# A change to a kernel

A Trainium2 kernel in Tile. Each change is traced through the code before it is run; then its result is given, and at the end why.

## The inputs

From the reference program:

~~~python
D_MODEL = 1024
BATCH = 1
SEQ = 1024
DEPTH = 1
CHUNK = 64
N_META = 16
Q_BLOCK = 128
N_PAD = Q_BLOCK - N_META
PREFIX = N_PAD + N_META
MIX_WIDTH = D_MODEL
RET_HEADS = 4
RET_DV = (MIX_WIDTH // 2) // RET_HEADS
RET_DK = RET_DV // 2
FOX_HEADS = 8
FOX_DH = (MIX_WIDTH // 2) // FOX_HEADS
D_FF = 2816
CONV_W = 3
ROPE_BASE = 10000.0
EPS = 1e-6
NEG = -1e30
RET_QK = RET_HEADS * RET_DK
RET_V = RET_HEADS * RET_DV
FOX_W = FOX_HEADS * FOX_DH
SPLIT_POINTS = (RET_QK, 2 * RET_QK, 2 * RET_QK + RET_V, 2 * RET_QK + 2 * RET_V,
                2 * RET_QK + 2 * RET_V + FOX_W, 2 * RET_QK + 2 * RET_V + 2 * FOX_W,
                2 * RET_QK + 2 * RET_V + 3 * FOX_W)
IN_WIDTH = 2 * RET_QK + 2 * RET_V + 3 * FOX_W + FOX_HEADS
kernel_name = "hymba_retention_fox_convffn_block"
_drawn_inputs = setup_inputs
def setup_inputs(seed: int = 0) -> dict:
    key = jax.random.key(seed)
    ks = jax.random.split(key, 13)
    f32 = jnp.float32
    return {
        "x": jax.random.normal(ks[0], (BATCH, SEQ, D_MODEL), f32),
        "meta_tokens": jax.random.normal(ks[1], (N_META, D_MODEL), f32),
        "attn_norm_g": 1.0 + 0.02 * jax.random.normal(ks[2], (DEPTH, D_MODEL), f32),
        "w_in": jax.random.normal(ks[3], (DEPTH, D_MODEL, IN_WIDTH), f32) * D_MODEL ** -0.5,
        "fox_forget_b": jax.random.uniform(ks[4], (DEPTH, FOX_HEADS), f32, 1.0, 5.0),
        "ret_norm_g": 1.0 + 0.02 * jax.random.normal(ks[5], (DEPTH, RET_V), f32),
        "w_out": jax.random.normal(ks[6], (DEPTH, MIX_WIDTH, D_MODEL), f32) * MIX_WIDTH ** -0.5,
        "ffn_norm_g": 1.0 + 0.02 * jax.random.normal(ks[7], (DEPTH, D_MODEL), f32),
        "w_up": jax.random.normal(ks[8], (DEPTH, D_MODEL, 2 * D_FF), f32) * D_MODEL ** -0.5,
        "conv_w": jax.random.normal(ks[9], (DEPTH, CONV_W, D_FF), f32) * CONV_W ** -0.5,
        "conv_b": 0.02 * jax.random.normal(ks[10], (DEPTH, D_FF), f32),
        "w_down": jax.random.normal(ks[11], (DEPTH, D_FF, D_MODEL), f32) * D_FF ** -0.5,
        "final_norm_g": 1.0 + 0.02 * jax.random.normal(ks[12], (D_MODEL,), f32),
    }
def setup_inputs(seed=0):
    import zlib
    import numpy as np
    out = dict(_drawn_inputs(seed))
    spreads = {}
    factors = {'attn_norm_g': 2.919,
     'ret_norm_g': 6.514,
     'ffn_norm_g': 4.136,
     'conv_b': 6.086,
     'final_norm_g': 2.891}
    for name, (base, spread) in spreads.items():
        noise = np.random.default_rng([zlib.crc32(name.encode()), seed]).standard_normal(out[name].shape)
        drawn = base * np.exp(spread * noise) if base else spread * noise
        out[name] = __import__('jax').numpy.asarray(drawn.astype(out[name].dtype))
    for name, factor in factors.items():
        out[name] = (out[name] * factor).astype(out[name].dtype)
    return out
~~~

## The kernel

This version passes the check below. Parts that the changes do not touch are left out, as marked.

~~~python
from contextlib import ExitStack, nullcontext
import numpy as np
import concourse.bass as bass
import concourse.tile as tile
from concourse import mybir
from concourse.bass import bass_isa
from concourse._compat import with_exitstack
F32 = mybir.dt.float32
F32R = mybir.dt.float32r
AF = mybir.ActivationFunctionType
ALU = mybir.AluOpType
PSUM = bass.MemoryType.PSUM
DRAM = bass.MemoryType.DRAM
P = 128
NM = 16
NF = 1024
NT = NM + NF
Q0 = 14
NQ = NT - Q0
KT = 8
# ... lines 21 to 31 left out
S_CW, S_CB, S_FB, S_END = 28, 94, 116, 124
# ... lines 33 to 50 left out
RV = 3
# ... lines 52 to 54 left out
NA = 6
NB_ = 0
RB = 2
# ... lines 58 to 72 left out
def tile_hymba_block(ctx, tc, xt, xn, wrv0, wrv1, wft, wout, wup, wdn, small, cst, rope, dtab, out):
    nc = tc.nc
    act, dve, pool, pe, sp = nc.scalar, nc.vector, nc.gpsimd, nc.tensor, nc.sync
    def f(t):
        return t.bitcast(F32)
    def mk(es, name, bufs=1, **kw):
        return es.enter_context(tc.tile_pool(name=name, bufs=bufs, reuse_waits="tile", **kw))
# ... lines 80 to 86 left out
    mix_d = [dr.tile([P, NQ], F32, name=f"mix{k}") for k in range(KT)]
    def bank(pl):
        n = names[id(pl)]
        return pl.tile([P, 512], F32, tag=n, name=n)
# ... lines 91 to 94 left out
    epsc = cp.tile([P, 1], F32, name="epsc")
# ... lines 96 to 100 left out
    def split(hi, lo, src, eng_lo):
        act.copy(hi, src)
        eng_lo.tensor_tensor(lo, src, f(hi), op=ALU.subtract)
    def rstd(d, n, src, scale, pl):
        pc, fc = (104, 10) if n == NT else (114, 9)
        ps = bank(pl)
        for c in range(fc):
            pe.matmul(ps[:pc, c:c + 1], lhsT=src[:, c::fc], rhs=ones, start=True, stop=True)
        r = cp.tile([P, 10], F32, tag="rst", name="rst", bufs=2)
        act.activation(r[:pc, :fc], ps[:pc, :fc], AF.Sqrt, bias=epsc[:pc], scale=scale)
        dve.reciprocal(r[:pc, :fc], r[:pc, :fc])
        sp.dma_start(d.rearrange("o (p c) -> (o p) c", c=fc), r[:pc, :fc])
    sp_ = mk(ctx, "st", 2)
    wa = ExitStack()
    xp = mk(wa, "xp")
    def xbuf(ci, name):
        return xp.tile([P, KT * 272 if ci == 0 else 2 * NQ], F32R, tag="x0" if ci == 0 else "xc", name=name,
                       bufs=2 if ci == 0 else 6)
    xc = [[xbuf(ci, f"x{e}{ci}")[:, :KT * (b - a)].rearrange("p (k n) -> p k n", k=KT) for e in "hl"]
          for ci, (a, b) in enumerate(zip(XG, XG[1:]))]
    def X(e, k, a, n):
        ci = max(i for i in range(4) if XG[i] <= a)
        return xc[ci][e][:, k, a - XG[ci]:a - XG[ci] + n]
# ... lines 124 to 128 left out
    def stage(nm, dt=F32):
        return sp_.tile([P, NT], dt, tag="st", name=nm)
    def load_ft(name, eng_lo, after=None):
        off = FX[name]
        hs, ls = [], []
        for half in range(2):
            raw = wf.tile([P, 512], F32, tag="raw", name="f_raw", bufs=RB)
            with tc.issue_after(after.ins) if after is not None else nullcontext():
                sp.dma_start(raw, wft[:, off + half * 512:off + (half + 1) * 512])
            h = wg.tile([P, 4, P], F32R, tag="fh", name="f_hi")
            l = wg.tile([P, 4, P], F32R, tag="fl", name="f_lo")
            split(h, l, raw.rearrange("p (a b) -> p a b", b=P), eng_lo)
            hs.append(h)
            ls.append(l)
        return hs, ls
    def proj_t(unit, chunks, t0):
        hs, ls = unit
        pss = []
        for a, n in chunks:
            pss.append(bank(pj)[:, :n])
# ... lines 149 to 153 left out
            yield pss[-1], (a, n)
# ... lines 155 to 160 left out
    def load_rv(p, wr, pool_, k):
        w = RVW[p]
        raw = pool_.tile([P, 520], F32, tag="raw", name="rv_raw", bufs=RV)
        sp.dma_start(raw[:, :w], (wrv0, wrv1)[p][:, k * w:(k + 1) * w])
        h = wr.tile([P, 520], F32R, tag="rh", name="rv_hi", bufs=8)
        l = wr.tile([P, 520], F32R, tag="rl", name="rv_lo", bufs=8)
        split(h[:, :w], l[:, :w], raw[:, :w], (dve if RVE == "dve" or (RVE == "mix" and k % 2) else pool) if p == 0 else (dve, pool)[W1[k]])
        return h, l
    def forget_gates(bb, z):
        n = 9 * NH_F
        zf = z.rearrange("p a b -> p (a b)")
        t1, t2, t3, t4 = [bb.tile([P, n], F32, tag=f"fg{i}", name=f"fg{i}") for i in range(4)]
        dve.scalar_tensor_tensor(t1, zf, -1.0, zf, op0=ALU.mult, op1=ALU.max)
        act.activation(t1, t1, AF.Exp, scale=-1.0)
        dve.tensor_scalar(t2, t1, 1.0, None, op0=ALU.add)
        dve.tensor_scalar(t3, t2, -1.0, None, op0=ALU.add)
        dve.tensor_scalar(t4, t3, 0.0, None, op0=ALU.is_equal)
        act.activation(t2, t2, AF.Ln)
        dve.tensor_tensor(t2, t2, t4, op=ALU.add)
        dve.tensor_tensor(t3, t3, t4, op=ALU.add)
        dve.reciprocal(t3, t3)
        dve.tensor_tensor(t1, t1, t3, op=ALU.mult)
        dve.tensor_tensor(t1, t1, t2, op=ALU.mult)
        dve.tensor_scalar(t2, zf, 0.0, None, op0=ALU.min)
        dve.tensor_tensor(t2, t2, t1, op=ALU.subtract)
        tri = bb.tile([P, 2 * P], F32, tag="tri", name="tri")
        sp.dma_start(tri, cst[:, P:3 * P])
        ps = bank(pq)
        pe.matmul(ps[:, :n], lhsT=tri[:, :P], rhs=t2, start=True, stop=True)
        pe.matmul(ps[:, n:2 * n], lhsT=tri[:, P:], rhs=t2, start=True, stop=True)
# ... lines 191 to 194 left out
        for j in range(1, 8):
            c = slice(NH_F * j, NH_F * (j + 1))
            dve.tensor_tensor(cp_[:, c], cp_[:, c], cp_[:, NH_F * (j - 1):NH_F * j], op=ALU.add)
        dve.tensor_tensor(cs[:, NH_F:], cs[:, NH_F:], cp_[:, :n - NH_F], op=ALU.subtract)
        pst = bank(pq)
# ... lines 200 to 209 left out
    def head_sum(h, rs_, sq, c_):
        pool.partition_all_reduce(rs_, sq, P, bass_isa.ReduceOp.add)
        sp.dma_start(ro_d[h][:, c_], rs_[0:1, :])
    def head_rstd(h):
# ... lines 214 to 216 left out
        act.activation(r[:114, :9], r[:114, :9], AF.Sqrt, bias=epsc[:114], scale=1.0 / P)
        dve.reciprocal(r[:114, :9], r[:114, :9])
        sp.dma_start(ro2, r[:114, :9])
    def retention(p, wt, ps_first):
        rw = RVW[p] - 256
        ots = [gp.tile([P, NQ], F32, tag="g", name="ot") for _ in range(2)]
        dts = []
        for s in range(2):
            dt = bk.tile([P, 514], F32, tag="dt", name="dt", bufs=2)
            sp.dma_start(dt, dtab[2 * p + s])
            dts.append(dt)
        rss = [bb.tile([P, P], F32, tag="rs", name="rs", bufs=2) for _ in range(2)]
# ... lines 229 to 233 left out
        for b in range(4):
# ... lines 235 to 241 left out
            for j in js:
# ... lines 243 to 247 left out
                else:
                    ps = bank(pj)
# ... lines 250 to 253 left out
                if p == 0:
                    dve.scalar_tensor_tensor(z[:r, j, :], ps[:r, 256:264], rj[:r, j:j + 1], sm[:r, S_FB:S_FB + 8],
                                             op0=ALU.mult, op1=ALU.add)
                cw = tb[:r, 0:128].rearrange("p (a c) -> p a c", c=32)
                sw = tb[:r, 128:384].rearrange("p (a b c) -> p a b c", b=2, c=32)
                t1 = bk.tile([P, 4, 2, 32], F32, tag="rt1", name="rt1", bufs=2)
                t2 = bk.tile([P, 4, 2, 32], F32, tag="rt2", name="rt2", bufs=2)
                dve.tensor_tensor(t1[:r], y[:r], cw.unsqueeze(2).to_broadcast([r, 4, 2, 32]), op=ALU.mult)
                dve.tensor_tensor(t2[:r, :, 0, :], y[:r, :, 1, :], sw[:, :, 0, :], op=ALU.mult)
                dve.tensor_tensor(t2[:r, :, 1, :], y[:r, :, 0, :], sw[:, :, 1, :], op=ALU.mult)
                dve.tensor_tensor(t1[:r], t1[:r], t2[:r], op=ALU.add)
                y4 = t1.rearrange("p a b c -> p a (b c)")
# ... lines 266 to 275 left out
            for nm in ("ka", "qa", "ql", "kb", "qb"):
# ... lines 277 to 282 left out
                ps = bank(pq)
# ... lines 284 to 294 left out
            for j in js:
# ... lines 296 to 298 left out
                else:
                    ps = bank(pj)
# ... lines 301 to 309 left out
            for s in range(2):
# ... lines 311 to 315 left out
                for (j, q_) in keys:
                    t0, r = TT[j]
                    n = g1 - q_
                    ps = bank(pq)
# ... lines 320 to 327 left out
                    split(sh[:r, :n], sl[:r, :n], sf[:r, :n], pool)
                    shs.append(sh)
                    sls.append(sl)
                po = bank(pv)
# ... lines 332 to 346 left out
                if b < 3:
                    pu = bank(pv)
# ... lines 349 to 356 left out
                    if b == 0:
                        dve.tensor_tensor(R[hs_], pu[hs_, 0:P], tmp[hs_], op=ALU.add)
                    else:
                        g256 = float((1.0 - 2.0 ** (-5 - h)) ** 256)
                        dve.scalar_tensor_tensor(R[hs_], R[hs_], g256, pu[hs_, 0:P], op0=ALU.mult, op1=ALU.add)
                        dve.tensor_tensor(R[hs_], R[hs_], tmp[hs_], op=ALU.add)
                    dve.tensor_tensor(R[hs_], R[hs_], pu[hs_, P:256], op=ALU.add)
# ... lines 364 to 369 left out
        def fin():
            for s in range(2):
                h = 2 * p + s
                sq = bb.tile([P, NQ], F32, tag="rsq", name="rsq") if p == 0 else stage("rsq")[:, :NQ]
                act.activation(sq, ots[s], AF.Square)
                if p == 1:
                    sqs.append(sq)
                    sp.dma_start(mix_d[h], ots[s])
                else:
                    for hf in range(2):
                        c_ = slice(hf * NQ // 2, (hf + 1) * NQ // 2)
                        rs_ = bb.tile([P, NQ // 2], F32, tag="rss", name="rss")
                        head_sum(h, rs_, sq[:, c_], c_)
# ... lines 383 to 392 left out
    sp.dma_start(sm, small)
    pool.memset(ones, 1.0)
    pool.memset(epsc, EPS)
    warm = cp.tile([P, 1], F32, name="warm")
    act.activation(warm, ones, AF.Sqrt)
# ... lines 398 to 404 left out
    for _ in range(WARM):
        pe.matmul(bank(pv), lhsT=zt[:, 0:P], rhs=zt[:, P:], start=True, stop=True)
# ... lines 407 to 412 left out
    ps_first = ([bank(pj) for _ in range(3)], [bank(pq) for _ in range(3)])
    def load_x(k, gi):
# ... lines 415 to 417 left out
        lx.append(sp.dma_start(xs, xt[:, k * NT + c0:k * NT + c1]))
        if gi == 0:
            wt0.append(load_rv(0, wr, xsp, k))
        g = sm[:, S_AG + k:S_AG + k + 1]
        act.activation(xc[gi][0][:, k, :], xs, AF.Copy, scale=g)
        dve.scalar_tensor_tensor(xc[gi][1][:, k, :], xs, g, f(xc[gi][0])[:, k, :], op0=ALU.mult, op1=ALU.subtract)
    def rt_cols(gi):
        tiles = TT[XT[gi]:XT[gi + 1]]
        n = len(tiles)
        r_ = rts[gi][:, XT[gi]:XT[gi] + n]
        for i, (t0, r) in enumerate(tiles):
            xr = xsp.tile([P, 1024], F32, tag="xr", name="xr", bufs=2)
            lx.append(sp.dma_start(xr[:r], xn[t0:t0 + r, :]))
            act.activation(xr[:r], xr[:r], AF.Square, accum_out=r_[:r, i:i + 1])
        act.activation(r_, r_, AF.Sqrt, bias=epsc, scale=1.0 / 1024)
# ... lines 433 to 447 left out
    mk_ = stage("mk")
# ... lines 449 to 452 left out
    ro_d = [dr.tile([1, NQ], F32, name=f"ro{h}") for h in range(4)]
    def norms():
# ... lines 455 to 457 left out
        ps = bank(pv)
# ... lines 459 to 466 left out
    mixg_d = [dr.tile([P, NQ], F32, name=f"mixg{h}") for h in range(7)]
    def gate(h, gt, o, late=False):
# ... lines 469 to 471 left out
        if late:
            sp.dma_start(o, ro_d[h].to_broadcast([P, NQ]))
# ... lines 474 to 477 left out
    def scale_rows(k):
        raw, rc = stage("sraw")[:, :NQ], stage("src")[:, :NQ]
        sp.dma_start(raw, mix_d[k])
        sp.dma_start(rc, ro_d[k].to_broadcast([P, NQ]))
        pool.tensor_tensor(raw, raw, rc, op=ALU.mult)
        sp.dma_start(mixg_d[k], raw)
    EARLY = 6
    units_w = ["fq0", "fk0", "fv0", "fq1", "fk1", "fv1", "rg2", "fq2", "fk2", "fv2", "rg3", "fq3", "fk3", "fv3"] + [f"wo{d}" for d in range(KT)]
    raws, wts, qst, kst = {}, {}, {}, {}
    def w_dma(u):
        if u < len(units_w):
            nm = units_w[u]
            src = wout[int(nm[2])] if nm[:2] == "wo" else wft[:, FX[nm]:FX[nm] + KT * P]
            raws[u] = []
            for hf in range(2):
                n = (NA - 4) * P if nm[:2] == "wo" and int(nm[2]) < EARLY and hf else 512
                raw = wf.tile([P, 512], F32, tag="raw", name="f_raw", bufs=RB)
                sp.dma_start(raw[:, :n], src[:, hf * 512:hf * 512 + n])
                raws[u].append((raw, n // P))
    gate(0, stage("gate")[:, :NQ], ots[0])
    fin()
    wt1 = [load_rv(1, wr, bb, k) for k in range(KT)]
    gate(1, stage("gate")[:, :NQ], ots[1])
# ... lines 501 to 537 left out
    rs_d = [dr.tile([1, NQ], F32, name=f"rs{i}") for i in range(2)]
    md = [dr.tile([2, 9 * P], F32, name=f"md{i}") for i in range(2)]
    def w_split(u):
        if u < len(units_w):
            wts[u] = []
            for raw, n in raws.pop(u):
                h = wg.tile([P, 4, P], F32R, tag="fh", name="f_hi")
                l = wg.tile([P, 4, P], F32R, tag="fl", name="f_lo")
                split(h[:, :n], l[:, :n], raw.rearrange("p (a b) -> p a b", b=P)[:, :n], dve)
                wts[u].append((h, l))
    def v_tiles(vst, p, g0, g1):
        T = bank(pT)
# ... lines 550 to 552 left out
        for a, b, r in ((g0, min(g1, 8), P), (8, g1, NT - 8 * P)):
            if a < b:
                src = T[:r, (a - g0) * P:(b - g0) * P].rearrange("p (j s e) -> p j s e", s=2, e=64)
                hi, lo = vaH[p % 2][:r, a:b, 0::2, :], vaL[p % 2][:r, a:b, 0::2, :]
                act.copy(hi, src)
                dve.tensor_tensor(lo, src, f(hi), op=ALU.subtract)
    def gate_tail(h, gt):
        o = stage("aux")[:, :NQ]
        act.activation(gt, gt, AF.Silu)
        sp.dma_start(o, ro_d[h].to_broadcast([P, NQ]))
# ... lines 563 to 571 left out
    def dense():
        late, c = [], 0
        def add(*x):
# ... lines 575 to 578 left out
        def tick():
            nonlocal c
            c += 1
            if late and c >= late[0][0]:
                late.pop(0)[1]()
                c = 0
        for u, nm in enumerate(units_w):
            kind, i_ = nm[:2], int(nm[2])
            if kind == "wo":
# ... lines 588 to 594 left out
            else:
                st = stage("vst" if kind == "fv" else "gate")
                st = st[:, :NQ] if kind == "rg" else st
            for ci, (a, n) in enumerate(chunks):
                ps = bank(pj)
                for k in range(KT):
                    w_h, w_l = (t[:, k % 4, :] for t in wts[u][k // 4])
                    for i, (w_, e) in enumerate(((w_h, 0), (w_h, 1), (w_l, 0))):
                        pe.matmul(ps[:, :n], lhsT=w_, rhs=X(e, k, t0 + a, n),
                                  start=(k == 0 and i == 0), stop=(k == KT - 1 and i == 2))
                        yield 120
# ... lines 606 to 613 left out
                if kind == "fv":
                    add((16, lambda st=st, i_=i_, g=VT[ci]: v_tiles(st, i_, *g)))
                if nm == "fv3":
                    for k in (2 * ci, 2 * ci + 1):
                        mt[k] = xbuf(ci, f"m{k}")[:, :2 * NQ].rearrange("p (i n) -> p i n", i=2)
                        if k < NA:
                            load_m(k, mt[k])
                    if ci in (1, 2):
                        add(*[(8, lambda k=k: split_m(k)) for k in (2 * ci - 2, 2 * ci - 1)])
            if kind == "rg":
                add(*[(14, g) for g in gate_tail(i_, st)])
        for _, g in late:
            yield 400
            g()
        wb_done[0] = True
        yield from fill(units_w.index("wo0"))
# ... lines 630 to 651 left out
    def max_step(h, j):
# ... lines 653 to 656 left out
        for ci, a in enumerate(range(0, w, 512)):
            n = min(512, w - a)
            last = a + n == w
            ps = bank(pS)
# ... lines 661 to 672 left out
    def max_rows(h, m2):
        s = h % 2
        T = bank(pT)
# ... lines 676 to 682 left out
    def head_units(h):
        us = []
        for ci, (qs, qn) in enumerate(CHUNKS):
            cur, w = [], 0
            for i, (t0, r) in enumerate(KTILES):
# ... lines 688 to 691 left out
                if w + n > 512:
                    us.append((h, ci, cur))
                    cur, w = [], 0
                cur.append((i, q0, n, w))
                w += n
            us.append((h, ci, cur))
        return us
    units = [u for h in range(NH_F) for u in head_units(h)]
    NU = len(units) // NH_F
    pt, po_ = {}, {}
    def part_s(t):
        h, ci, parts = units[t]
        s = h % 2
        ps = bank(pS)
# ... lines 706 to 708 left out
        for (i, q0, n, off) in parts:
# ... lines 710 to 719 left out
            else:
                spans.append([r, off, off + n])
# ... lines 722 to 731 left out
    def part_v(t):
# ... lines 733 to 735 left out
        P2 = pt.pop(t)[0]
        last_u = t + 1 == len(units) or units[t + 1][:2] != (h, ci)
        if (h, ci) not in po_:
            po_[h, ci] = bank(pO)
# ... lines 740 to 751 left out
        if h not in o_t:
            o_t[h] = fp.tile([P, NQ], F32, tag="o", name="o", bufs=2)
# ... lines 754 to 768 left out
    def norm1(h):
# ... lines 770 to 773 left out
        rc = stage("rc")[:, :NQ] if wA[0] is None else wA[0].tile([P, NQ], F32, tag="rc", name="rc", bufs=1)
        sp.dma_start(rc[HS[s]], rs_d[s].to_broadcast([64, NQ]))
        o_t[h] = (o, rc)
    def norm2(h):
        p, s = divmod(h, 2)
        h_ = HS[s]
        o, rc = o_t.pop(h)
# ... lines 781 to 786 left out
    def load_m(k, m):
        raw = f(m)[:, 1, :]
        with tc.issue_after(dup[0].ins):
            sp.dma_start(raw, mixg_d[k])
    def split_m(k):
        m = mt[k]
        split(m[:, 0, :], m[:, 1, :], f(m)[:, 1, :], dve)
    hres = [dr.tile([P, NQ], F32, name=f"hres{d}") for d in range(EARLY)]
    hst = {}
    def h_load(d):
        if d < EARLY:
            hst[d] = stage("hst")[:, :NQ] if wA[0] is None else wA[0].tile([P, NQ], F32, tag="hst", name="hst", bufs=3)
            sp.dma_start(hst[d], xt[:, d * NT + Q0:(d + 1) * NT])
    def fill(u0):
        pss = {}
        def part(d, ci, ks, first, stop):
            if first:
                pss[ci] = bank(pj)
            ps, (a, n) = pss[ci], CH_Q[ci]
            for k in ks:
                w_h, w_l = (t[:, k % 4, :] for t in wts[u0 + d][k // 4])
                for i, (w_, hl) in enumerate(((w_h, 0), (w_h, 1), (w_l, 0))):
                    pe.matmul(ps[:, :n], lhsT=w_, rhs=mt[k][:, hl, a:a + n],
                              start=(first and k == ks[0] and i == 0), stop=(stop and k == ks[-1] and i == 2))
                    yield 160
            if stop:
                dve.tensor_tensor(hst[d][:, a:a + n], ps[:, :n], hst[d][:, a:a + n], op=ALU.add)
        h_load(0)
        w_dma(u0 + 1)
        for d in range(EARLY):
            h_load(d + 1)
            if d == 0:
                yield from part(d, 0, range(4), True, False)
                yield from part(d, 1, range(4), True, False)
                split_m(4)
                split_m(5)
                yield from part(d, 0, range(4, 6), False, True)
                yield from part(d, 1, range(4, 6), False, True)
            else:
                yield from part(d, 0, range(6), True, True)
                w_split(u0 + d + 1)
                w_dma(u0 + d + 2)
                yield from part(d, 1, range(6), True, True)
# ... lines 830 to 832 left out
            yield from part(d, 2, range(6), True, True)
            sp.dma_start(hres[d], hst[d])
        w_split(u0 + EARLY + 1)
# ... lines 836 to 841 left out
    def run(upto):
        while done[0] < upto:
            c = next(dn, 0)
# ... lines 845 to 849 left out
    F = EARLY * 9 * NA * 160
# ... lines 851 to 858 left out
    with tc.manual_schedule(engines=ENG):
        for s_ in range(2):
            rs_ = fp.tile([P, NQ], F32, tag="o", name="rss", bufs=2)
            head_sum(2 + s_, rs_, sqs[s_], slice(0, NQ))
# ... lines 863 to 879 left out
        for t in range(len(units) + LAG):
            h, at = divmod(t, NU)
            if h < 7:
                want = GOAL[h] + (GOAL[h + 1] - GOAL[h]) * (at + 1) // NU
# ... lines 884 to 886 left out
            if h == 6 and at == 4:
                fqs.close()
                wA[0] = mk(fqs, "wA", side="right")
            if h == 6 and at == 4:
                m7 += [mt[7][:, 0, :], mt[7][:, 1, :]]
            if h == 6 and at == 12:
                load_m(6, mt[6])
            if h == 7 and at == 4:
# ... lines 895 to 899 left out
            if 0 < h and at == 6:
                norm1(h - 1)
            if 0 < h and at == 10:
                norm2(h - 1)
            if t < len(units):
                if h < 7:
                    if at == 0 and h > 0:
                        prep_q(h + 1)
                    if at == 1 and h > 0:
                        prep_k(h + 1)
                    for j in range(9):
                        if SPLIT[j] == at:
                            max_step(h + 1, j)
                    if at == SPLIT[8]:
                        m2 = max_end(h + 1)
                    if at == SPLIT[8] + 1:
                        max_rows(h + 1, m2)
            run(want)
            if t - LAG >= 0:
                part_v(t - LAG)
        run(1 << 50)
    fqs.close()
    fa.close()
    ef.close()
    pa, pb, pc, px = (mk(ctx, n, 2, space=PSUM) for n in ("psa", "psb", "psc", "psx"))
    names.update({id(pa): "psa", id(pb): "psb", id(pc): "psc", id(px): "psx"})
    PAIR = ((0, 514, 258, 2), (514, 512, 256, 0))
    ORD = (6, 7, 0, 1, 2, 3, 4, 5)
    SEQ = (("A11", "B11"), ("S2", "T2"), ("A12", "B21"), ("S3", "T3"), ("S1", "T1"), ("A22", "T4"), ("S4", "B22"))
    CK = (KT - NA) * P
    KH = NFT // 2
    bo, ho, hz = (ExitStack() for _ in range(3))
    b0 = mk(bo, "b0", side="right")
    h1 = mk(ho, "h1", side="right")
    wo = mk(ho, "wo", side="right")
    h0 = mk(hz, "h0", side="right")
    Hp = [(h0, h1)[p].tile([P, KT, PAIR[p][1]], F32, name=f"Hp{p}") for p in range(2)]
    hsave = [dr.tile([P, NQ], F32, name=f"hs{d}") for d in range(KT)]
    ops = [{}, {}]
    def b_tile(p, nm):
        if p == 0:
            ops[p][nm] = b0.tile([P, 2, 4, 258 if nm in ("B11", "B21") else 256], F32R, name=f"B0{nm}")
        else:
            n = 256
            t = xp.tile([P, KT * 272], F32R, tag="x0", name=f"B1{nm}", bufs=2) if nm == "B11" else \
# ... lines 945 to 959 stand in the diff
        pss = [bank((pa, pb)[di % 2]) for _ in ch]
        k0 = NA if d < EARLY else 0
        for k in range(k0, KT):
            if d < EARLY:
                w_h, w_l = (w_[:, (k - NA) * P:(k - NA + 1) * P] for w_ in w)
            else:
                w_h, w_l = (w_[:, k % 4, :] for w_ in w[k // 4])
            for i, (w_, hl) in enumerate(((w_h, 0), (w_h, 1), (w_l, 0))):
                for ps, (a, n) in zip(pss, ch):
                    pe.matmul(ps[:, :n], lhsT=w_, rhs=mt[k][:, hl, c0 + a:c0 + a + n],
                              start=(k == k0 and i == 0), stop=(k == KT - 1 and i == 2))
            if k == KT // 2:
                yield None
        yield pss, ch
    accs = [None, None]
    def rest_h(p, d, r):
        c0, cw, _, _ = PAIR[p]
        for ps, (a, n) in zip(*r):
            hsl = Hp[p][:, d, a:a + n]
            dve.tensor_tensor(hsl, ps[:, :n], hsl, op=ALU.add)
        sp.dma_start(hsave[d][:, c0:c0 + cw], Hp[p][:, d, :])
        if d == ORD[0]:
# ... lines 982 to 990 stand in the diff
        ps = bank(px)
        m = len(starts)
        for j, s_ in enumerate(starts):
            pe.matmul(ps[:, j:j + 1], lhsT=accs[p][:, s_:s_ + P], rhs=ones, start=True, stop=True)
        r = wo.tile([P, 5], F32, tag="fr", name="fr", bufs=2)[:, :m]
        act.activation(r, ps[:, :m], AF.Sqrt, bias=epsc, scale=1.0 / 1024)
        dve.reciprocal(r, r)
        dgs = []
        for j in range(m):
            dgs.append(wo.tile([P, P], F32, tag="dg", name="dg", bufs=3))
            dve.tensor_scalar(dgs[-1], idf, r[:, j:j + 1], None, op0=ALU.mult)
            if j == 2:
                yield
        pr = bank(px)
        for j in range(m):
            o_ = pr[:, j * P:(j + 1) * P] if j < 4 else ps[:, P:2 * P]
            pe.matmul(o_, lhsT=on, rhs=dgs[j], start=True, stop=True)
        yield [(pr, 0, 512)] + ([(ps[:, 2 * P - 2:2 * P], 512, 2)] if p == 0 else [])
    def build(p, prs):
        c0, cw, n, off = PAIR[p]
        H_ = Hp[p]
        c2 = cw - 256
        def hn(d):
            if d == 0 and p == 0:
                h2 = H_[:, :, 512:514]
                dve.tensor_tensor(h2, h2, sm[:, S_FG:S_FG + KT].unsqueeze(2).broadcast_to([P, KT, 2]), op=ALU.mult)
                dve.tensor_tensor(h2, h2, prs[1][0].unsqueeze(1).broadcast_to([P, KT, 2]), op=ALU.mult)
            h = H_[:, d, :512]
            dve.scalar_tensor_tensor(h, h, sm[:, S_FG + d:S_FG + d + 1], prs[0][0], op0=ALU.mult, op1=ALU.mult)
        def hi(t, src):
            act.copy(t[:, 0], src)
        def lo(t, src, eng):
            eng.tensor_tensor(t[:, 1], src, f(t[:, 0]), op=ALU.subtract)
        half = lambda i, c, w=256: H_[:, 4 * i:4 * i + 4, c:c + w]
        B11, B12, B21, B22 = (half(i, c) for i in range(2) for c in (off, c2))
        def raw(nm, i, c, w):
            t = b_tile(p, nm)
            src = half(i, c, w)
            hi(t, src)
            lo(t, src, pool)
        def tsub(nm, x, y):
            v = stage(nm)[:, :1024].rearrange("p (k n) -> p k n", k=4)
            dve.tensor_tensor(v, x, y, op=ALU.subtract)
            return v
# ... lines 1035 to 1041 stand in the diff
        for d in range(2, 4):
            hn(d)
# ... lines 1044 to 1065 stand in the diff
    raws = {}
    def raw_load(ft, pl):
        raws[ft] = [pl.tile([P, 2, 512], F32, tag="uraw", name="u_raw", bufs=2) for _ in range(2)]
        for hf in range(2):
            sp.dma_start(raws[ft][hf].rearrange("p a b -> p (a b)"), wup[ft, :, hf * 1024:(hf + 1) * 1024])
    srcs, units_u, first = {}, {}, {}
    def sums(ft, nm):
        r0, r1 = raws[ft]
        A = {"A11": r0[:, 0], "A21": r0[:, 1], "A12": r1[:, 0], "A22": r1[:, 1]}
        s_ = srcs.setdefault(ft, dict(A))
        t = Wr.tile([P, 512], F32, tag=nm, name=nm)
        x, y, o = {"S1": ("A21", "A22", ALU.add), "S2": ("S1", "A11", ALU.subtract),
                   "S3": ("A11", "A21", ALU.subtract), "S4": ("A12", "S2", ALU.subtract)}[nm]
        pool.tensor_tensor(t, s_[x], s_[y], op=o)
        s_[nm] = t
    def split_u(t, src, eng):
        act.copy(t[:, 0], src)
        eng.tensor_tensor(t[:, 1], src, f(t[:, 0]), op=ALU.subtract)
    def unit(ft, i):
        nm = SEQ[i][0]
        if (ft, i) in first:
            t = first[ft, i]
        else:
            t = Wu.tile([P, 2, 512], F32R, tag="unit", name="unit", bufs=5)
        split_u(t, srcs[ft][nm], dve)
        units_u[ft, i] = t
    BK = {}
    def prod(ft, i, p):
        nm = SEQ[i][1]
        n = 258 if p == 0 and i in (0, 2) else 256
        key = (ft, p, "ababcbc"[i])
        new = i in (0, 1, 4)
        if new:
            BK[key] = bank({"a": pa, "b": pb, "c": pc}[key[2]])
        ps = BK[key]
        w, o = units_u[ft, i], ops[p][nm]
        for k in range(4):
            for j, (wi, hl) in enumerate(((0, 0), (0, 1), (1, 0))):
                pe.matmul(ps[:, :n], lhsT=w[:, wi, k * P:(k + 1) * P], rhs=o[:, hl, k, :],
                          start=(new and k == 0 and j == 0), stop=(k == 3 and j == 2), skip_group_check=not new)
    s1t, ats, bts = {}, {}, {}
    def post(ft, i, p):
        c0, _, n, off = PAIR[p]
        B_ = lambda x: BK[ft, p, x][:, off if x == "a" else 0:][:, :256]
        fr = 512 * p
        if i == 0:
            s1t[p] = Wu.tile([P, 256], F32, tag=f"s1{p}", name="s1")
            act.copy(s1t[p], B_("a"))
        elif i == 1:
            if p == 0:
                ats[ft] = Wu.tile([P, NQ], F32, tag="at", name="at")
            at = ats[ft]
            dve.tensor_tensor(at[:, c0 + n:c0 + n + 256], B_("b"), s1t[p], op=ALU.add)
        elif i == 2:
            act.copy(ats[ft][:, c0:c0 + n], BK[ft, p, "a"][:, :n])
        elif i == 3:
            if p == 0:
                bts[ft] = Wu.tile([P, NF], F32, tag="bt", name="bt")
            dve.tensor_tensor(bts[ft][:, fr + 256:fr + 512], B_("b"), s1t[p], op=ALU.add)
        elif i == 4:
            x = bts[ft][:, fr + 256:fr + 512]
            dve.tensor_tensor(x, B_("c"), x, op=ALU.add)
        elif i == 5:
            dve.tensor_tensor(bts[ft][:, fr:fr + 256], B_("b"), s1t[p], op=ALU.add)
        else:
            x = ats[ft][:, c0 + n:c0 + n + 256]
            dve.tensor_tensor(x, B_("c"), x, op=ALU.add)
    cas, us = {}, {}
    def conv1(ft):
        at = ats[ft]
        cw = [sm[:, S_CW + 22 * i + ft:S_CW + 22 * i + ft + 1] for i in range(3)]
        ca = cas[ft] = stage("ca")[:, :NF]
        act.activation(ca, at[:, 0:NF], AF.Copy, scale=cw[0])
        dve.scalar_tensor_tensor(ca, at[:, 1:1 + NF], cw[1], ca, op0=ALU.mult, op1=ALU.add)
        dve.scalar_tensor_tensor(ca, at[:, 2:2 + NF], cw[2], ca, op0=ALU.mult, op1=ALU.add)
    u_d = {nm: dr.tile([KH, P, 512], F32, name=f"u{nm}") for nm in ("B11", "B12", "B21", "B22", "T1", "T2", "T3", "T4")}
    s_d = {nm: dr.tile([KH, P, 512], F32, name=f"w{nm}") for nm in ("S1", "S2", "S3", "S4")}
    old = {}
    def t_load(kt):
        old[kt] = po_s.tile([P, 2, 512], F32, tag="old", name="old")
        sp.dma_start(old[kt][:, 0], u_d["T1"][kt])
        sp.dma_start(old[kt][:, 1], u_d["B12"][kt])
    def conv2(ft):
        ca = cas.pop(ft)
        act.activation(ca, ca, AF.Silu, bias=sm[:, S_CB + ft:S_CB + ft + 1])
        u = us[ft] = po_s.tile([P, 2, 512], F32, tag="u", name="u", bufs=2)
        dve.tensor_tensor(u.rearrange("p a b -> p (a b)"), bts.pop(ft), ca, op=ALU.mult)
        hi = ft // KH
        kt = ft % KH
        for t_ in range(2):
            sp.dma_start(u_d[f"B{1 + hi}{1 + t_}"][kt], u[:, t_])
    def tsum(ft):
        u = us.pop(ft)
        kt = ft % KH
        def one(nm, x, y):
            tg = "T2" if nm == "T1" else nm
# ... lines 1162 to 1165 left out
        if ft < KH:
            one("T1", u[:, 1], u[:, 0])
        else:
            o = old.pop(kt)
            t2 = one("T2", u[:, 1], o[:, 0])
            one("T3", u[:, 1], o[:, 1])
            one("T4", u[:, 0], t2)
    sdt = {}
    def sd_load(ft):
        kt, hf = divmod(ft, 2)
        sdt[0] = sd_buf[:, 0:1024].rearrange("p (a b) -> p a b", a=4)
        sdt[1] = sd_buf[:, 1024:2048].rearrange("p (a b) -> p a b", a=4)
# ... lines 1178 to 1180 left out
    def sd_sum(ft):
# ... lines 1182 to 1184 left out
        pool.tensor_tensor(S1, A21, A22, op=ALU.add)
# ... lines 1186 to 1188 left out
        for nm, t in zip(("S1", "S2", "S3", "S4"), (S1, S2, S3, S4)):
            sp.dma_start(s_d[nm][kt][:, 256 * hf:256 * hf + 256], t)
    DSEQ = (("A11", "B11"), ("S2", "T2"), ("A12", "B21"), ("S3", "T3"), ("S1", "T1"), ("A22", "T4"), ("S4", "B22"))
# ... lines 1192 to 1197 left out
    def d_load(g):
        if g < 7 * KH and g not in d_raw:
            i, kt = divmod(g, KH)
            pl, tg, nb = (Wr, "uraw", 2) if g < 2 else (dp[0], "draw", 6)
            d_raw[g] = pl.tile([P, 2, 512], F32, tag=tg, name="d_raw", bufs=nb)
            for x in range(2):
                sp.dma_start(d_raw[g][:, x], d_src(DSEQ[i][x], kt))
    def d_unit():
        g, x = divmod(d_next[0], 2)
        if g >= 7 * KH:
            return
        d_next[0] += 1
        if x == 0:
            d_load(g)
        i, kt = divmod(g, KH)
        pl, nb = (Wu, 5) if g < 2 else (dp[1], 12)
        t = pl.tile([P, 2, 512], F32R, tag="unit", name="d_u", bufs=nb)
        split_u(t, d_raw[g][:, x], dve)
        d_units[g, x] = t
        if x == 1:
            d_raw.pop(g)
            if dp[0] is not None:
                d_load(g + 5)
    X = Y = None
    def d_mm(g, j, c, n, new):
        i, kt = divmod(g, KH)
        a_, b_ = d_units[g, 0], d_units[g, 1]
        ps = (X, Y)[i in (1, 3, 5)][j]
        for m, (wi, hl) in enumerate(((0, 0), (0, 1), (1, 0))):
            pe.matmul(ps[:, c:c + n], lhsT=a_[:, wi, j * P:(j + 1) * P], rhs=b_[:, hl, c:c + n],
                      start=(new and m == 0), stop=(kt == KH - 1 and m == 2), skip_group_check=i in (2, 3, 5, 6))
    wz = ExitStack()
# ... lines 1230 to 1261 stand in the diff
        rest_h(1, 7, r)
        wb.close()
        Wr = mk(wz, "Wr")
# ... lines 1265 to 1293 stand in the diff
        post(0, 0, 0)
        next(bld)
        next(bld)
        unit(0, 3)
        lastp = [(1, 0)]
        for x, (i, p) in enumerate([(2, 0), (3, 0), (4, 0), (0, 1), (1, 1), (5, 0), (2, 1), (6, 0),
                                    (3, 1), (4, 1), (5, 1), (6, 1)]):
            prod(0, i, p)
            post(0, *lastp.pop())
            next(bld, None)
            if x == 0:
                unit(0, 4)
            if x == 3:
                unit(0, 5)
            if x == 4:
                unit(0, 6)
            if x == 7:
                for _ in bld:
                    pass
                ho.close()
                po_ = mk(bo, "po", side="right")
                raw_load(1, po_)
                sums(1, "S1")
                sums(1, "S2")
            if x >= 9:
                unit(1, x - 9)
            if x == 10:
                sums(1, "S3")
            lastp.append((i, p))
        po_s = po_
        sd_load(0)
        for ft in range(1, NFT):
            pl = (Wr, po_s)
            for i in range(7):
# ... lines 1328 to 1330 left out
                if (pf, pi) == (0, 6):
                    post(0, *lastp.pop())
# ... lines 1333 to 1346 left out
                if i == 5:
                    sd_sum(ft - 1)
                    sd_load(ft)
                g = 7 * ft + i + LA
                if g < 7 * NFT:
                    unit(*divmod(g, 7))
                else:
                    d_unit()
                if ft + 1 < NFT:
                    if i in (3, 4, 6):
                        sums(ft + 1, {3: "S1", 4: "S2", 6: "S3"}[i])
        post(NFT - 1, 6, 0)
        post(NFT - 1, 6, 1)
        conv1(NFT - 1)
        conv2(NFT - 1)
        tsum(NFT - 1)
        sd_sum(NFT - 1)
        bo.close()
        do = ExitStack()
        dp[0] = mk(do, "dr", side="right")
        dp[1] = mk(do, "du", side="right")
        for g in range(2, 6):
            d_load(g)
        H2 = [xp.tile([P, 2 * NQ], F32, tag="xc", name=f"H{i}", bufs=6)[:, :2 * NF].rearrange("p (a n) -> p a n", a=2)
              for i in range(4)]
        H = [H2[d % 4][:, d // 4] for d in range(KT)]
        H0, H1 = slice(0, 512), slice(512, NF)
        X = [bank(pl) for pl in (pa, pa, pc, pc)]
        Y = [bank(pl) for pl in (pb, pb, px, px)]
        s1d = {}
        def d_post(i, j):
            ps = (X, Y)[i in (1, 3, 5)][j]
            if i == 0:
                if j % 2 == 0:
                    s1d[j] = Wu.tile([P, NF], F32, tag="bt", name="s1d") if j else Wu.tile([P, NQ], F32, tag="at", name="s1d")
                    s1d[j], s1d[j + 1] = s1d[j][:, 0:512], s1d[j][:, 512:1024]
                act.copy(s1d[j], ps)
                for d, c in ((j, H1), (4 + j, H0), (4 + j, H1)):
                    pool.tensor_tensor(H[d][:, c], H[d][:, c], s1d[j], op=ALU.add)
                return
            for d, c in {1: [(j, H1)], 2: [(j, H0)], 3: [(4 + j, H1)], 4: [(4 + j, H1)], 5: [(4 + j, H0)]}[i]:
                dve.tensor_tensor(H[d][:, c], ps, H[d][:, c], op=ALU.add)
        es = None
        acs = {}
        def sq_add(ci, d):
            c0, n = FCH[ci]
            hsl = H[d][:, c0:c0 + n]
            if ci not in acs:
                acs[ci] = es.tile([P, n], F32, name=f"ac{ci}")
                act.activation(acs[ci], hsl, AF.Square)
            else:
                sq = es.tile([P, 512], F32, tag="sq4", name="sq4", bufs=4)[:, :n]
                act.activation(sq, hsl, AF.Square)
                (pool if ci == 0 else dve).tensor_tensor(acs[ci], acs[ci], sq, op=ALU.add)
        prd = {}
        def f_norm(ci):
            c0, n = FCH[ci]
            m = n // P
            ps = (pb, px)[ci % 2].tile([P, 512], F32, tag=("psb", "psx")[ci % 2], name="nps")
            for j in range(m):
                pe.matmul(ps[:, j:j + 1], lhsT=acs[ci][:, j * P:(j + 1) * P], rhs=ones, start=True, stop=True)
            r = es.tile([P, 4], F32, tag="fr", name="fr", bufs=3)[:, :m]
            act.activation(r, ps[:, :m], AF.Sqrt, bias=epsc, scale=1.0 / 1024)
            dve.reciprocal(r, r)
            pr = (pb, px)[ci % 2].tile([P, 512], F32, tag=("psb", "psx")[ci % 2], name="pr")[:, :n]
            for j in range(m):
                dg = es.tile([P, P], F32, tag="dg", name="dg", bufs=4)
                dve.tensor_scalar(dg, idf, r[:, j:j + 1], None, op0=ALU.mult)
                pe.matmul(pr[:, j * P:(j + 1) * P], lhsT=on, rhs=dg, start=True, stop=True)
# ... lines 1416 to 1437 left out
        for g in range(7 * KH):
# ... lines 1439 to 1467 left out
            for _ in range(3):
                if d_next[0] < 2 * (g + 5):
                    d_unit()
        for hf in range(2):
            for j in range(4):
# ... lines 1473 to 1475 left out
                dve.tensor_tensor(hsl, X[j][:, 256 * hf:256 * hf + 256], hsl, op=ALU.add)
# ... lines 1477 to 1486 left out
def _tables():
# ... lines 1488 to 1495 left out
    for p in range(2):
        ws = [gam[2 * p + s] ** (t - blk0) for s in range(2)]
        ws += [gam[2 * p + s] ** (blk0 + 256 - t) * 0.125 for s in range(2)]
        cw = np.stack([w[:, None] * cos for w in ws], 1)
        sw = np.stack([np.stack([-w[:, None] * sin, w[:, None] * sin], 1) for w in ws], 1)
        row = np.concatenate([cw.reshape(NT, 128), sw.reshape(NT, 256)], 1)
# ... lines 1502 to 1509 left out
        same = (k // 64) == (q // 64)
# ... lines 1511 to 1519 left out
def _pack(inputs):
# ... lines 1521 to 1530 left out
    wo = a["w_out"][0].reshape(8, P, 8, P).transpose(2, 1, 0, 3).reshape(8, P, 1024)
# ... lines 1532 to 1538 left out
    ar = {"xt": xt.reshape(P, -1), "xn": np.concatenate([a["meta_tokens"], a["x"][0]], 0), "wrv0": rv[0], "wrv1": rv[1], "wft": wft, "wout": wo, "wup": wu, "wdn": wd, "small": sm,
          "cst": cst, "rope": rope, "dtab": dtab}
    return {k: np.ascontiguousarray(x) for k, x in ar.items()}
def kernel(**inputs):
# ... lines 1543 to 1547 left out
    o = nc.dram_tensor("out_0_dram", (NF, NF), F32, kind="ExternalOutput").ap()
# ... lines 1549 to 1552 left out
    return np.ascontiguousarray(got.T).reshape(1, NF, NF)
~~~

## The check

Each version is built for the chip and then run in the instruction-level simulator with its race detector on. The run must end, and the outputs must be finite and agree with the reference within bounds. A version can fail by a data race, a semaphore race, a deadlock, NaN or inf, wrong values, a read of memory that it has not written, or a refusal by the build. The simulator fills memory that was never written with NaN and refuses most reads of bytes that still belong to an earlier tile. Tile gives a tile its slot at its first write; tiles of one tag take their slots in the order in which the code first writes them, while other ready work may be reordered; a deadlock over slots is found when the kernel is built.

## Change 1, to the kernel above

~~~diff
--- before.py
+++ after.py
@@ -945,15 +945,12 @@
                 xp.tile([P, 2 * NQ], F32R, tag="xc", name=f"B1{nm}", bufs=6)
             ops[p][nm] = t[:, :8 * n].rearrange("p (h k n) -> p h k n", h=2, k=4)
         return ops[p][nm]
-    wo_raw = {}
+    w6 = [xp.tile([P, 2 * NQ], F32R, tag="xc", name=n_, bufs=6)[:, :EARLY * CK].rearrange("p (d c) -> p d c", d=EARLY)
+          for n_ in ("wo_raw", "wo_h", "wo_l")]
     def load_w(d):
-        wo_raw[d] = wo.tile([P, CK], F32, name=f"wo_raw{d}")
-        sp.dma_start(wo_raw[d], wout[d][:, NA * P:])
+        sp.dma_start(f(w6[0][:, d]), wout[d][:, NA * P:])
     def split_w(d):
-        wh = wo.tile([P, CK], F32R, tag="eh", name="wo_h", bufs=2)
-        wl = wo.tile([P, CK], F32R, tag="el", name="wo_l", bufs=2)
-        split(wh, wl, wo_raw[d], pool)
-        return wh, wl
+        split(w6[1][:, d], w6[2][:, d], f(w6[0][:, d]), pool)
     def rest_mm(p, di, d, w):
         c0, cw, _, _ = PAIR[p]
         ch = [(0, 258), (258, 256)] if p == 0 else [(0, 512)]
@@ -982,9 +979,9 @@
             accs[p] = stage("acc")[:, :cw] if p == 0 else f(xp.tile([P, KT * 272], F32R, tag="x0", name="acc1", bufs=2)[:, :512])
             act.activation(accs[p], Hp[p][:, d, :], AF.Square)
         else:
-            sq = stage("sq3")[:, :cw] if p == 0 else bank(pc)
+            sq = stage("sq3")[:, :cw]
             act.activation(sq, Hp[p][:, d, :], AF.Square)
-            (dve, pool)[p == 0].tensor_tensor(accs[p], sq, accs[p], op=ALU.add)
+            pool.tensor_tensor(accs[p], sq, accs[p], op=ALU.add)
     on = wo.tile([P, P], F32, name="on")
     def norm(p):
         starts = [0, 128, 256, 384] + ([386] if p == 0 else [])
@@ -1035,7 +1032,7 @@
         def tput(nm, v):
             t = b_tile(p, nm)
             hi(t, v)
-            lo(t, v, dve)
+            return lambda: lo(t, v, dve)
         for d in range(2):
             hn(d)
         yield
@@ -1044,22 +1041,26 @@
         raw("B11", 0, 0, n)
         yield
         T1 = tsub("T1", B12, B11)
-        hn(4)
-        yield
-        for d in range(5, 8):
+        for d in range(4, 8):
             hn(d)
         yield
         T2 = tsub("T2", B22, T1)
-        tput("T2", T2)
-        yield
+        t2 = tput("T2", T2)
         raw("B21", 1, 0, n)
-        tput("T1", T1)
         yield
         T3 = tsub("T3", B22, B12)
-        tput("T3", T3)
+        t2()
         yield
+        t3 = tput("T3", T3)
+        t1 = tput("T1", T1)
         T4 = tsub("T4", B21, T2)
-        tput("T4", T4)
+        t4 = tput("T4", T4)
+        yield
+        t3()
+        yield
+        t1()
+        yield
+        t4()
         yield
         raw("B22", 1, c2, 256)
         yield
@@ -1230,32 +1231,36 @@
     LA = 3
     with tc.manual_schedule(engines=ENG):
         pool.memset(on, 1.0)
-        small = [d for d in ORD if d < EARLY] * 2
-        for d in small[:EARLY]:
+        for d in range(EARLY):
             load_w(d)
-        ew = [split_w(small.pop(0)) for _ in range(2)]
+        for d in range(2):
+            split_w(d)
         def h_loads(p):
             c0, cw, _, _ = PAIR[p]
             for d in ORD:
                 sp.dma_start(Hp[p][:, d, :], hres[d][:, c0:c0 + cw] if d < EARLY else
                              xt[:, d * NT + Q0 + c0:d * NT + Q0 + c0 + cw])
         def wo_w(d):
-            return ew.pop(0) if d < EARLY else wts[units_w.index(f"wo{d}")]
+            return (w6[1][:, d], w6[2][:, d]) if d < EARLY else wts[units_w.index(f"wo{d}")]
         h_loads(0)
         for di, d in enumerate(ORD):
             *_, r = rest_mm(0, di, d, wo_w(d))
-            if d < EARLY:
-                ew.append(split_w(small.pop(0)))
+            if di < 4:
+                split_w(di + 2)
             rest_h(0, d, r)
+            if di == 0:
+                act.activation(warm, epsc, AF.Sqrt)
             if di == 1:
                 h_loads(1)
-        *_, r = rest_mm(1, 0, 6, wo_w(6))
+        mm = rest_mm(1, 0, 6, wo_w(6))
+        next(mm)
         nrm = norm(0)
         next(nrm)
+        r = next(mm)
+        mm = rest_mm(1, 1, 7, wo_w(7))
+        bld = build(0, next(nrm))
+        next(mm)
         rest_h(1, 6, r)
-        mm = rest_mm(1, 1, 7, wo_w(7))
-        next(mm)
-        bld = build(0, next(nrm))
         r = next(mm)
         next(bld)
         next(bld)
@@ -1265,29 +1270,27 @@
         raw_load(0, Wr)
         for di, d in enumerate(ORD[2:], 2):
             *_, r = rest_mm(1, di, d, wo_w(d))
-            if small:
-                ew.append(split_w(small.pop(0)))
             next(bld, None)
-            if di == 4:
-                next(bld)
             rest_h(1, d, r)
             if di == 3:
                 sums(0, "S1")
                 sums(0, "S2")
                 fu = xp.tile([P, 2 * NQ], F32R, tag="xc", name="fu", bufs=6)[:, :2048].rearrange("p (i h n) -> p i h n", i=2, h=2)
                 first.update({(0, i): fu[:, i] for i in range(2)})
+            if di == 4:
                 unit(0, 0)
-        for _ in bld:
-            pass
         hz.close()
         Wu = mk(wz, "Wu")
         prod(0, 0, 0)
+        unit(0, 1)
         nrm = norm(1)
         next(nrm)
-        unit(0, 1)
+        next(bld)
         sums(0, "S3")
         sums(0, "S4")
         prod(0, 1, 0)
+        for _ in bld:
+            pass
         bld = build(1, next(nrm))
         sd_buf = xp.tile([P, KT * 272], F32, tag="x0", name="sd", bufs=2)
         unit(0, 2)
~~~

### Trace

1. The diff by hunk.
- Lines 945 on: the six `wo_raw{d}` tiles and the tags `eh`/`el` of pool `wo` go. `w6`, three tiles of pool `xp`, tag `xc`, bufs=6, replaces them.
- `rest_h`: `sq3` for p=1 moves from a `pc` bank to `stage`, tag `st`. The add for p=1 moves to `pool` too.
- `build`: `tput` returns the `lo` half as a closure, and the order of T1..T4, `raw("B21")` and the yields changes.
- Opening of the schedule: `load_w` for d=0..5, `split_w` for 0 and 1, then `split_w(di + 2)` for di=0..3. A `warm` Sqrt is added. `rest_mm(1, 0, 6)` is interleaved with `norm(0)`.
- Tail: `unit(0, 0)` moves to di=4, `unit(0, 1)` moves before `norm(1)`, and draining of `bld` moves after `prod(0, 1, 0)`.

2. Shapes of `w6`. Each tile is `[P, 2 * NQ]`, with NQ = 1040 - 14 = 1026, so 2052 elements. `EARLY * CK` = 6 * (8-6)*128 = 1536, which fits. The view `(d c)` with d=6 gives 256 columns per d. `wout[d][:, NA * P:]` is columns 768..1023, 256 wide. The DMA goes through `f(...)`, so both sides are F32 and there is no cast. `split` writes F32R through ACT and Pool, all in SBUF. The operands are legal.

3. Are the slices of `w6` written before use? `split_w(0)` and `split_w(1)` come before the loop, and `split_w(di + 2)` gives d=2 at di=0, up to d=5 at di=3. `rest_mm(0, di, d)` reads d=0 at di=2 and d=5 at di=7. Every d is split earlier in the code, and p=1 reads the same slices again. The content question closes on `if di < 4: split_w(di + 2)`.

4. Which slots does `w6` get? Tag `xc` has 6. `xbuf` gives `x0` for ci=0 and `xc` for ci>0. In `dense`, at `fv3`, `mt[k] = xbuf(ci, ...)` for k = 2ci and 2ci+1. So `mt[0]` and `mt[1]` are in `x0`, and `mt[2]`..`mt[7]` are six tiles of `xc`. All six slots are held when the last phase begins, provided these tiles still have readers.

5. Are there such readers? `rest_mm` has `k0 = NA if d < EARLY else 0`. For d=6 and d=7 it reads `mt[k]` for k=0..7; for d<6 it reads k=6 and 7. `ORD` begins 6, 7, and both p run. So the last reader of `mt[2]`..`mt[5]` is `rest_mm(1, 1, 7)`, and the last reader of `mt[6]` and `mt[7]` is the p=1 loop over `ORD[2:]`. No `xc` slot can be released before the k=2 matmuls of `rest_mm(1, 1, 7)` are done.

6. The first write of `w6[0]` is `sp.dma_start(f(w6[0][:, d]), ...)` for d=0, the start of the scheduled block. It is the seventh `xc` tile and must wait for a slot, thus for `rest_mm(1, 1, 7)`. What does that need?
- On the PE, the block is in written order under `tc.manual_schedule(engines=ENG)`, if PE is in `ENG`, whose value is left out.
- The data chain can be followed too. `h_loads(0)` and `h_loads(1)` are on the same SP queue, written after `load_w`. `rest_h(0, d, r)` needs `Hp[0]`.
- `rest_mm(p, di)` takes banks from `(pa, pb)[di % 2]`, two bufs each, and p=0 takes two per call. di=0 fills `pa` and di=1 fills `pb`. di=2 (d=0) needs two `pa` banks, in tag order before those of `rest_mm(1, ...)`, and its weights are `w6[1][:, 0]`, which come from `w6[0]`.

The tag order `rest_mm(0, 2, 0)` before `rest_mm(1, 1, 7)` closes the loop: `w6[0]` waits for `mt[2]`, `mt[2]` for `rest_mm(1, 1, 7)`, that for the earlier `pb` banks such as `rest_mm(0, 3, 1)`, and those matmuls for `w6`. This is a cycle on every schedule.

7. Did the old code meet the same wait? It did not: `wo_raw{d}`, `eh` and `el` were in pool `wo`. The first `xc` tile after `mt[7]` was `fu`, written at the p=1 di=3 step, after `rest_mm(1, 1, 7)` had been issued, so `mt[2]`'s slot could come free for it.

8. Second place: `tsub` calls `stage(nm)`, tag `st`, pool made by `mk(ctx, "st", 2)`, two slots. For p=0 the new order is: T1 written, T2 written, `hi` of T2, then `T3 = tsub("T3", B22, B12)`. Can T3 get a slot? T1 is still to be read by `tput("T1", T1)` (ACT and `t1()`), both later; T2 is still to be read by `t2()` and by `T4 = tsub("T4", B21, T2)`, both later. Neither slot is free. T3 is written on DVE before `t2()` and `t1()` on DVE in written order, so it waits for reads behind it. The old order finished `tput("T2", T2)` and `tput("T1", T1)` before T3, which released T1. This is another wait of the same class.

9. `rest_h(1, d)` now also takes an `st` slot for `sq3` between the steps of `bld`. With T1 and T2 held, that write on ACT finds no slot either. It makes step 8 worse and adds no other class.

10. The rest, briefly. The `warm` activation reads `epsc`, which `pool.memset(epsc, EPS)` wrote, and rewrites a tile of its own. In the interleaving, `next(mm)` returns at k == 4 (`yield None`) and the later `next(mm)` yields `pss, ch`, so `r` is the pair that `rest_h` wants. `accs[0]` is complete before `norm(0)`, since every `rest_h(0, d, r)` precedes it. `unit(0, 1)` reads the source that `sums(0, "S2")` set at di=3. For p=1, `sq3` is `stage("sq3")[:, :512]`, in SBUF, so the Pool add is legal.

11. Weighing. No shape, content or operand fault was found. Two slot cycles stand: `w6` in `xc` while `mt[2]`..`mt[7]` hold all six slots, and T3 in `st` while T1 and T2 hold both. The first is met first and rests on printed lines alone. The forecast is a deadlock over slots, found when the kernel is built.

Verdict before the run: it deadlocks (chance of passing: 4 in 100).

### Result

The version deadlocked.

~~~text
DeadlockException: Deadlock detected!
Tile wo_raw_7581 (needed by I-7600, InstDMACopy from kernel.py::951) is waiting for a slot of tag 'xc' of pool 'xp' (bufs=6); all of that tag's slots are held by m2_6222, m3_6224, m4_6303, m5_6305, m6_6386, m7_6387.
If the tiles on a line above must be live at the same time, raise bufs= for their tag or give some of them another tag.
  line 1552, in kernel: with tile.TileContext(nc, schedule_with_timeline_sim=True) as tc:
~~~

## Trying a fix

Step 6 found this: `wo_raw_7581`, first written by I-7600 at line 951, wants an `xc` slot of `xp` while `m2_6222` to `m7_6387` hold all six. The repair needs storage idle until `rest_mm` ends; B0 `T4` and `B22` supply it. Steps 8 and 9 need mending too.

~~~diff
--- before.py
+++ after.py
@@ -939,5 +939,5 @@
     def b_tile(p, nm):
         if p == 0:
-            ops[p][nm] = b0.tile([P, 2, 4, 258 if nm in ("B11", "B21") else 256], F32R, name=f"B0{nm}")
+            ops[p][nm] = b0.tile([P, 2, 4, 258 if nm in ("B11", "B21") else 256], F32R, tag=f"B0{nm}", name=f"B0{nm}")
         else:
             n = 256
@@ -946,10 +946,10 @@
             ops[p][nm] = t[:, :8 * n].rearrange("p (h k n) -> p h k n", h=2, k=4)
         return ops[p][nm]
-    w6 = [xp.tile([P, 2 * NQ], F32R, tag="xc", name=n_, bufs=6)[:, :EARLY * CK].rearrange("p (d c) -> p d c", d=EARLY)
-          for n_ in ("wo_raw", "wo_h", "wo_l")]
+    w6 = [b_tile(0, nm) for nm in ("T4", "B22")]
     def load_w(d):
-        sp.dma_start(f(w6[0][:, d]), wout[d][:, NA * P:])
+        sp.dma_start(f(w6[d // 4][:, 1, d % 4]), wout[d][:, NA * P:])
     def split_w(d):
-        split(w6[1][:, d], w6[2][:, d], f(w6[0][:, d]), pool)
+        wh, wl = (w6[d // 4][:, e, d % 4] for e in range(2))
+        split(wh, wl, f(wl), pool)
     def rest_mm(p, di, d, w):
         c0, cw, _, _ = PAIR[p]
@@ -980,7 +980,7 @@
             act.activation(accs[p], Hp[p][:, d, :], AF.Square)
         else:
-            sq = stage("sq3")[:, :cw]
+            sq = stage("sq3")[:, :cw] if p == 0 else bank(pc)
             act.activation(sq, Hp[p][:, d, :], AF.Square)
-            pool.tensor_tensor(accs[p], sq, accs[p], op=ALU.add)
+            (dve, pool)[p == 0].tensor_tensor(accs[p], sq, accs[p], op=ALU.add)
     on = wo.tile([P, P], F32, name="on")
     def norm(p):
@@ -1047,21 +1047,20 @@
         T2 = tsub("T2", B22, T1)
         t2 = tput("T2", T2)
+        t1 = tput("T1", T1)
         raw("B21", 1, 0, n)
         yield
-        T3 = tsub("T3", B22, B12)
         t2()
         yield
+        t1()
+        T3 = tsub("T3", B22, B12)
         t3 = tput("T3", T3)
-        t1 = tput("T1", T1)
+        yield
+        t3()
         T4 = tsub("T4", B21, T2)
         t4 = tput("T4", T4)
         yield
-        t3()
-        yield
-        t1()
+        raw("B22", 1, c2, 256)
         yield
         t4()
-        yield
-        raw("B22", 1, c2, 256)
         yield
     raws = {}
@@ -1242,5 +1241,5 @@
                              xt[:, d * NT + Q0 + c0:d * NT + Q0 + c0 + cw])
         def wo_w(d):
-            return (w6[1][:, d], w6[2][:, d]) if d < EARLY else wts[units_w.index(f"wo{d}")]
+            return [w6[d // 4][:, e, d % 4] for e in range(2)] if d < EARLY else wts[units_w.index(f"wo{d}")]
         h_loads(0)
         for di, d in enumerate(ORD):
~~~

Six weights fit as four in B0 `T4` and two in B0 `B22`, with no added bytes. `T4` is rewritten at di=6, after d=3; `B22` at di=7, after d=5's matmuls. T1 and T3 free their `st` slots before T3 and T4 need them. `B22` is now read before `hz.close()`. Risks are the in-place Pool split, the earlier use of `b0` space, and a wait in left-out lines; none outweighs the closed cycles. Chance of passing: 77 in 100.

The patched version was refused by the build.

~~~text
DOES NOT COMPILE: [INTERNAL_ERROR] [NCC_INLA001] Unhandled exception with message: === BIR verification failed ===
Reason: Instruction output is consumed by FP32r matmult I-7743 but is not rounded to FP32r
Instruction: I-7599
Opcode: DMACopy
Instruction Source: (DMACopy: I-7599)Source Kernel "kernel:"File "kernel.py",line 950
Output index: 0
Argument AP:
Access Pattern: [[2048,128],[1,256]]
Offset: 1024
Memory Location: {B0T4_7581}@SB<0,171872>(128x8192)#Internal DebugInfo: <B0T4_7581||[128, 2, 4, 256]>
[cut]
~~~

### A second try, on top of the first

The slot deadlock is gone and the scheduling finished; a fault of the first patch now shows. The message, cut at its end, names DMACopy I-7599 from line 950, writing `B0T4_7581` at offset 1024 with 256 elements per partition. That is `f(w6[0][:, 1, 0])`, the d=0 low half used as the raw buffer. The build counts this unrounded DMA output as an input of FP32r matmul I-7743, although `split_w` overwrites the same bytes through Pool. Why it does not accept that overwrite, when `split_m` works in place on `mt`, is not shown by the message. The repair must keep DMA output out of every tile that a matmul reads. Six F32 raw tiles of 1024 bytes per partition in `wo`, as before the change, do so; the rounded halves stay in `b0` and are split once.

~~~diff
--- before.py
+++ after.py
@@ -947,9 +947,11 @@
         return ops[p][nm]
     w6 = [b_tile(0, nm) for nm in ("T4", "B22")]
+    wo_raw = {}
     def load_w(d):
-        sp.dma_start(f(w6[d // 4][:, 1, d % 4]), wout[d][:, NA * P:])
+        wo_raw[d] = wo.tile([P, CK], F32, name=f"wo_raw{d}")
+        sp.dma_start(wo_raw[d], wout[d][:, NA * P:])
     def split_w(d):
         wh, wl = (w6[d // 4][:, e, d % 4] for e in range(2))
-        split(wh, wl, f(wl), pool)
+        split(wh, wl, wo_raw[d], pool)
     def rest_mm(p, di, d, w):
         c0, cw, _, _ = PAIR[p]
~~~

ACT and Pool now write all weight bytes that FP32r matmuls read, from separate F32 tiles, so the refused producer is gone. The raw tiles take 6144 bytes per partition in `wo`, where the passing version spent 10240 on raw and split weights, so the space should fit. The schedule was already found free of deadlock; the changed buffer waits are small. The remaining risk is wrong values or a race, since the first try never reached the simulator. Chance of passing: 86 in 100.

The patched version passed the check.

The run confirms the patched version as a whole: `w6` in two `b0` tiles, raw tiles in `wo`, the `st` order, `sq3` back in `bank(pc)`; no hunk was tested alone, and it was not run on a chip. It cures the fault. For p=1 it gives up the Pool add and `stage` slot. "storage idle until `rest_mm` ends" is false of `T4`: it is rewritten at di=6, with the matmuls of d=5 still to come. "The repair must keep DMA output out of every tile that a matmul reads" is too strict: `load_m` puts DMA output into `mt`, which the matmuls read after `split_m`, and that passes the build. "ACT and Pool now write all weight bytes" is false: `w_split` uses `dve` for `wo6` and `wo7`.

## Why change 1 failed

The rule that decides the deadlock is in its message: a new tile of a tag needs a slot whose holder has been released. Before the change `wo_raw{d}`, `eh` and `el` stood in pool `wo`, so these writes needed no slot of `xc`.

The first try met a second rule, in the build's refusal: as the message puts it for the DMA of these weights, an output that the build counts as consumed by an FP32r matmul must be rounded to FP32r by the instruction that writes it; not every write falls under it, since `load_m`'s DMA into `mt` passes the build. It did not count the DMA of these weights as rounded. In the code Pool overwrites those bytes before the matmul reads them; why the build still counted the DMA is not shown. For the weights of d<6 the kernel before the change kept the DMA in F32 tiles of their own, and so does the last patch; ACT and Pool then write the halves that the matmuls read.

On a chip. The build stops while the instructions are being ordered, so no program exists and nothing reaches a chip.

The trace in hindsight. Steps 4 to 6 decided it. One false count, in step 6: "It is the seventh `xc` tile". `xc` was first filled by the hi and lo tiles of chunks 1 to 3 (six), then by `mt[2]` to `mt[7]` (six), so the first tile of `w6` is the thirteenth of the tag in the printed lines. The six live holders are right. Step 6 also says "The tag order `rest_mm(0, 2, 0)` before `rest_mm(1, 1, 7)` closes the loop", but by `(pa, pb)[di % 2]` the first takes `pa` banks and the second a `pb` bank, so no tag order joins those two. The pair that does close the loop is the one named next, `rest_mm(0, 3, 1)` before `rest_mm(1, 1, 7)`, both in `pb`.

The `st` waits of steps 8 and 9 were not shown by a run, since the first build stopped at `xc`. The patched version has neither: `t1()` stands before T3, `t3()` before T4, and `sq3` for p=1 is in a `pc` bank.

Step 10 passed over one place. With the changed yields, `raw("B22", 1, c2, 256)` for p=0 would read `Hp[0]` after `hz.close()`. The patched version reads it at di=7, before the close; no run tested that place alone. Step 6 leaves PE order open because `ENG` is left out; the data and bank chain carries it without that.

To carry over. When a change moves a tile to a shared tag, list who holds that tag's slots at the tile's first write, and check that, for each new tile, one of them has a last use that does not itself wait for the new tile, be it through data, engine order or another tag's slots.
